# A change to a kernel

A Trainium2 kernel in raw Bass. Each change is traced through the code before it is run; then its result is given, and at the end why.

## The inputs

From the reference program:

~~~python
D_MODEL = 1024
BATCH = 1
SEQ = 256
DEPTH = 2
DEC_BATCH = 8
DEC_SEQ = 4
PAST_LEN = 1024
PAGE_SIZE = 128
N_EVEN = (DEPTH + 1) // 2
N_ODD = DEPTH // 2
HD_A = 64
D_A = D_MODEL // 2
H_A = D_A // HD_A
MOBA_BLOCK = 256
MOBA_TOPK = 3
Q_CHUNK = 16
N_BUCKETS = 32
MAX_DISTANCE = 128
C_CONV = D_MODEL // 2
CONV_W = 31
D_IN_EVEN = 3 * D_A + 2 * C_CONV
D_MIX_EVEN = D_A + C_CONV
D_GM = D_MODEL
GM_CHUNK = 128
G_C = 8
CG = D_GM // G_C
N_MEM = 256
H_X = 4
HD_X = D_MODEL // H_X
N_EXPERTS = 16
N_GROUPS = 4
EPG = N_EXPERTS // N_GROUPS
TOP_K = 2
D_FF = 512
ALPHA = (2 * DEPTH) ** 0.25
BETA = (8 * DEPTH) ** -0.25
LN_EPS = 1e-5
kernel_name = 'hybrid_moba_conv_gmlp_moe_decoder_step'
~~~

The reference program's inputs, by name, type and shape:

~~~text
x_prompt: float32 [1, 256, 1024]
x_sample: float32 [8, 4, 1024]
cache_k: float32 [1, 80, 128, 8, 64]
cache_v: float32 [1, 80, 128, 8, 64]
state_conv: float32 [1, 8, 30, 512]
cache_mem_k: float32 [2, 8, 256, 4, 256]
cache_mem_v: float32 [2, 8, 256, 4, 256]
page_table: int32 [8, 8]
mem_prompt: float32 [1, 256, 1024]
rel_bias: float32 [32, 8]
w_in_even: float32 [1, 1024, 2560]
conv_w: float32 [1, 31, 512]
conv_b: float32 [1, 512]
conv_ln_g: float32 [1, 512]
conv_ln_b: float32 [1, 512]
w_out_even: float32 [1, 1024, 1024]
w_in_odd: float32 [1, 1024, 2048]
sgu_ln_g: float32 [1, 1024]
sgu_ln_b: float32 [1, 1024]
sgu_w: float32 [1, 8, 128, 128]
sgu_b: float32 [1, 8, 128]
w_out_odd: float32 [1, 1024, 1024]
w_xq: float32 [2, 1024, 1024]
w_xkv: float32 [2, 1024, 2048]
w_xo: float32 [2, 1024, 1024]
w_router: float32 [1024, 16]
router_bias: float32 [16]
w_exp_gate: float32 [2, 16, 1024, 512]
w_exp_up: float32 [2, 16, 1024, 512]
w_exp_down: float32 [2, 16, 512, 1024]
ln_g: float32 [2, 3, 1024]
ln_b: float32 [2, 3, 1024]
~~~

## The kernel

This version passes the check below. Parts that the changes do not touch are left out, as marked.

~~~python
from contextlib import ExitStack
import numpy as np
import concourse.bass as bass
from concourse import mybir
ALU = mybir.AluOpType
ACT = mybir.ActivationFunctionType
X = mybir.AxisListType.X
F32 = mybir.dt.float32
I32 = mybir.dt.int32
P = 128
D = 1024
SEQ = 256
DB, DS = 8, 4
NTOK = SEQ + DB * DS
S0 = SEQ
DEPTH = 2
# ... lines 17 to 20 left out
CC, CW = 512, 31
NB_BUCKET, MAXDIST = 32, 128
NMEM, HX, HDX = 256, 4, 256
NE, NG, EPG, DFF = 16, 4, 4, 512
FT = D // P
ALPHA = (2 * DEPTH) ** 0.25
EPS = 1e-5
NEG = -1e30
# ... lines 29 to 38 stand in the diff
    n = np.maximum(n, 0)
    half = NB_BUCKET // 2
    nf = np.maximum(n, 1).astype(np.float32)
# ... lines 42 to 44 left out
def shape_constants():
    c = np.zeros((P, NCONST), np.float32)
    c[:, C_ID:C_ID + P] = np.eye(P)
    row = np.arange(P)
    b4, q = row // 32, row % 4
    for g in range(2):
        for b in range(DB):
            for j in range(DS):
                seen = (b == 4 * g + b4) & (j <= q)
                c[:, C_OWN + 32 * g + 4 * b + j] = np.where(seen, 0.0, NEG)
    c[:, C_IDX:C_IDX + 4] = np.arange(1, 5)
# ... lines 56 to 61 stand in the diff
        t[32 * j + bucket(n)[n >= 0], T_OH4 + np.arange(380)[n >= 0]] = 1
        k = np.arange(PAST)
        t[32 * j + bucket(PAST + j - k), T_OHS + k] = 1
# ... lines 65 to 74 stand in the diff
        u += [("K", 4 * g + b) for b in range(4)] + [("V", 4 * g + b) for b in range(4)]
    for l in range(DEPTH):
# ... lines 77 to 85 left out
def tile_order():
    t = []
    def add(stage, n, owners):
        t.extend((stage, i, owners[i % len(owners)]) for i in range(n))
# ... lines 90 to 114 left out
    for l in range(DEPTH):
# ... lines 116 to 137 left out
        for b in range(4, 8):
            add(f"xkt{l}{b}", 4, "vs")
        add(f"xspt{l}1", 1, "v")
        add(f"xo{l}", 8, "v")
# ... lines 142 to 155 stand in the diff
    return t
PTPO = [("pt", 0), ("pt", 1), ("pt", 2), ("pt", 3), ("po", 0), ("pt", 4), ("pt", 5), ("po", 1),
        ("pt", 6), ("pt", 7), ("po", 2), ("po", 3)]
XPTPO = [("xpt", 0), ("xpt", 1), ("xpo", 0), ("xpt", 2), ("xpo", 1), ("xpt", 3), ("xpo", 2), ("xpo", 3)]
# ... lines 160 to 166 stand in the diff
    UIDX = {u: i for i, u in enumerate(units)}
    tiles = tile_order()
    TIDX = {(s, i): n for n, (s, i, _) in enumerate(tiles)}
    OWNER = [o for _, _, o in tiles]
    CUM = {"v": [0], "s": [0]}
# ... lines 172 to 174 left out
    with ExitStack() as ctx:
        def sb(name, shape, dt=F32):
            return ctx.enter_context(nc.sbuf_tensor(name, shape, dt))
        def sem(name):
            return ctx.enter_context(nc.semaphore(name))
        ring = sb("ring", [P, SLOTS, UNIT])
        xT = sb("xT", [P, FT, NTOK])
        zT = sb("zT", [P, FT, NTOK])
        mixT = sb("mixT", [P, FT, NTOK])
        qT = sb("qT", [P, FT, NTOK])
# ... lines 185 to 198 stand in the diff
        psN = ctx.enter_context(nc.psum_tensor("psN", [P, 512], F32))
        psV = ctx.enter_context(nc.psum_tensor("psV", [P, 512], F32))
        def view(off, *shape):
            n = int(np.prod(shape))
            v = arena[:, off:off + n]
            if len(shape) == 2:
                return v.rearrange("p (a b) -> p a b", b=shape[1])
            if len(shape) == 3:
                return v.rearrange("p (a b c) -> p a b c", b=shape[1], c=shape[2])
            return v
        ident = cst[:, C_ID:C_ID + P]
# ... lines 210 to 218 left out
        xtok = view(7168, 3, 1024)
# ... lines 220 to 225 left out
        SBIAS = view(15160, 1024)
        OBIAS = view(16184, 2, 32)
# ... lines 228 to 233 stand in the diff
        XPTS = view(512, 2, 128)
# ... lines 235 to 238 left out
        XPT = view(10240, 2, 512)
# ... lines 240 to 251 stand in the diff
        WLD = view(12800, 8, 128)
        BSG = view(13824, 8, 128)
        WBD = arena[0:32, 14848:15104].rearrange("p (g t) -> p g t", g=8)
# ... lines 255 to 258 left out
        acc_full = sem("acc_full")
        emptied = {"v": sem("emptied_by_dve"), "s": sem("emptied_by_act")}
# ... lines 261 to 266 left out
        in_misc = sem("in_router_bias")
        in_pages = sem("in_pages")
        ones_set = sem("ones_set")
# ... lines 270 to 282 left out
        squared = sem("squared")
        std_ready = sem("std_ready")
        scaled = sem("scaled")
        x_ready = sem("x_ready")
# ... lines 287 to 292 left out
        sq_v = sem("v_squared")
        std_v = sem("v_std")
        scl_v = sem("v_scaled")
# ... lines 296 to 305 stand in the diff
        w_masked = sem("w_masked")
        mixed = sem("mixed")
        out_even = sem("out_even")
        out_mem = sem("out_mem")
# ... lines 310 to 316 stand in the diff
            eng.wait_ge(acc_full, TIDX[stage, i] + 1)
        def bank_free(pe, stage, i):
            n = TIDX[stage, i] - NACC
            if n >= 0:
                o = OWNER[n]
                pe.wait_ge(emptied[o], CUM[o][n + 1])
        def evacuated(eng, stage, i):
            n = TIDX[stage, i]
            eng.wait_ge(emptied[OWNER[n]], CUM[OWNER[n]][n + 1])
        def owned(who, stage, n):
            return [i for i in range(n) if OWNER[TIDX[stage, i]] == who]
        def slot(u):
            return ring[:, u % SLOTS, :]
# ... lines 330 to 334 left out
        def arrived(eng, u, more=0):
            eng.wait_ge(unit_in[u % SLOTS], LANDED[u] + more)
        def xr(nth):
            return 8 * (nth + 1)
        READER = {("in_even", 0): ("q", 3), ("in_even", 1): ("k", 3), ("in_even", 2): ("v", 2),
# ... lines 340 to 344 left out
        for l in range(DEPTH):
            for n in range(2):
                READER["out", l, n] = (f"o{l}", 4 * n + 3)
                READER["xq", l, n] = (f"xq{l}", 4 * n + 3)
# ... lines 349 to 362 stand in the diff
        block = ctx.enter_context(nc.Block())
        @block.sync
        def _(sp):
            sp.dma_start(xtok[:, 0:2, :], x_prompt[0].rearrange("(t p) d -> p t d", p=P)).then_inc(in_x, 16)
            sp.dma_start(xtok[0:32, 2, :], x_sample.rearrange("b s d -> (b s) d")).then_inc(in_x, 16)
            sp.dma_start(pages[:, :], page_table.rearrange("(a b) n -> a (b n)", a=1)).then_inc(in_pages, 16)
            def mat(w, n):
                return w[:, 512 * n:512 * n + 512].rearrange("(k p) n -> p k n", p=P)
            def load(u, dst8):
# ... lines 372 to 395 left out
                sp.dma_start(dst8, src).then_inc(s, 16)
            u = 0
            while u < len(units):
                if units[u][0] == "K" and units[u][1] == 0:
                    sp.wait_ge(in_pages, 16)
# ... lines 401 to 405 left out
                l = units[u][1]
                def expert_pair(i, first):
                    for j in range(6):
# ... lines 409 to 415 stand in the diff
                        sp.dma_start(slot(u + j).rearrange("p (k n) -> p k n", k=k),
                                     w[l, bass.ds(e, 1)].rearrange("a (k p) n -> p (a k) n", p=P))\
# ... lines 418 to 423 left out
        def _(pe):
            def mm(out, lhsT, rhs, first, last):
                return pe.matmul(out, lhsT, rhs, start=first, stop=last)
            def project(stage, u, rhs, j0, ready=None, cols=NTOK):
                W = slot(u).rearrange("p (k n) -> p k n", k=8)
                arrived(pe, u)
                for j in range(4):
                    bank_free(pe, stage, j0 + j)
                    for k in range(8):
                        if ready and j == 0:
# ... lines 434 to 444 stand in the diff
            for i in range(8):
                bank_free(pe, "x", i)
# ... lines 447 to 449 left out
                last.then_inc(acc_full, 1)
# ... lines 451 to 454 left out
            last.then_inc(acc_full, 1)
# ... lines 456 to 458 left out
            last.then_inc(acc_full, 1)
# ... lines 460 to 483 left out
            W = slot(2).rearrange("p (k n) -> p k n", k=8)
# ... lines 485 to 532 left out
            def sample_values(g):
# ... lines 534 to 545 left out
                for b4 in range(4):
                    b = 4 * g + b4
                    u = UIDX["V", b]
                    V = slot(u).rearrange("p (k n) -> p k n", k=8)
# ... lines 550 to 589 left out
            mean_tile("cmean", mixT[:, 4:8, :], ones_c, 4, lambda k: pe.wait_ge(conv_step, 8 * (CW - 1) + 2 * k + 2))
            mean_tile("cvar", zT, ones_c, 4, lambda k: pe.wait_ge(sq_c, 1))
            sample_values(1)
            def cross(l):
                nth = 3 * l + 1
                u0 = UIDX["xkv", l, 0]
                def mem_keys(i):
                    u = u0 + i // 2
                    W = slot(u).rearrange("p (k n) -> p k n", k=8)
                    arrived(pe, u)
                    bank_free(pe, f"mk{l}", i)
                    for c in range(2):
                        j = 2 * (i % 2) + c
                        for k in range(8):
# ... lines 604 to 617 stand in the diff
                    mem_keys(i)
                for i in range(4):
                    n, t = i // 2, i % 2
                    u = u0 + 2 + n
                    W = slot(u).rearrange("p (k n) -> p k n", k=8)
# ... lines 623 to 626 left out
                    last.then_inc(acc_full, 1)
# ... lines 628 to 665 left out
                def values(g):
# ... lines 667 to 674 left out
                    for b4 in range(4):
                        b = 4 * g + b4
                        u = UIDX["mem", l, b]
                        V = slot(u).rearrange("p (c t n) -> p c t n", c=2, n=1024)[:, 1]
# ... lines 679 to 687 left out
                for s, i in XPTPO:
# ... lines 689 to 703 left out
                    last.then_inc(acc_full, 1)
# ... lines 705 to 709 left out
                for i in range(4):
# ... lines 711 to 718 stand in the diff
                    a = min(P * t, NTOK - P)
                    for k in range(8):
                        if t == 0:
# ... lines 722 to 786 stand in the diff
                        for g in range(4):
                            last = pe.transpose(ACC("wm", i)[:, P * g:P * g + P], WLD[:, 4 * i + g, :], ident)
                        last.then_inc(acc_full, 1)
                    for i in range(6):
                        t, half = i // 2, i % 2
                        n = P if t < 2 else 32
                        bank_free(pe, "vtok", i)
                        for f in range(4):
                            if i < 2:
                                pe.wait_ge(vn_ready, 4 * half + f + 1)
                            last = pe.transpose(ACC("vtok", i)[0:n, P * f:P * f + P],
                                                vT[:, 4 * half + f, P * t:P * t + n], ident)
                        last.then_inc(acc_full, 1)
# ... lines 800 to 821 left out
            for i in range(6):
                t, half = i // 2, i % 2
# ... lines 824 to 828 left out
        def evac(eng, who, stage, n, body):
            for i in owned(who, stage, n):
                full(eng, stage, i)
                body(i, ACC(stage, i)).then_inc(emptied[who], 1)
# ... lines 833 to 840 left out
        def common(eng, who, between=lambda: None):
            copy, scale = copier(eng, who), scaler(eng, who)
# ... lines 843 to 859 left out
            return dict(
# ... lines 861 to 877 left out
                mktok=lambda l: evac(eng, who, f"mktok{l}", 4, lambda i, a: copy(
# ... lines 879 to 885 stand in the diff
                    ytok[0:rows(i // 2), i // 2, 512 * (i % 2):512 * (i % 2) + 512], a[0:rows(i // 2), :])),
            )
        def ptpo(eng, who, table, l=None):
            copy = copier(eng, who)
            for s, i in table:
                stage = s if l is None else f"{s}{l}"
# ... lines 892 to 909 left out
        def _(dve):
            steps = [0]
            def link(ins):
                steps[0] += 1
                ins.then_inc(dve_step, 1)
                dve.wait_ge(dve_step, steps[0])
            taps = [(w, f, part) for w in range(CW) for f in range(4) for part in range(2)]
            def conv_taps(n):
                for _ in range(min(n, len(taps) - done[0])):
# ... lines 919 to 922 left out
                    if w:
                        dve.wait_ge(conv_step, done[0] - 7)
                        ins = dve.scalar_tensor_tensor(out=y, in0=u, scalar=tap, in1=y, op0=ALU.mult, op1=ALU.add)
# ... lines 926 to 928 left out
                    done[0] += 1
# ... lines 930 to 936 stand in the diff
            dve.tensor_copy(parT[:, :, :], ACC("par", 0)[:, 0:112].rearrange("p (f c) -> p f c", f=8)).then_inc(emptied["v"], 1)
            full(dve, "cpar", 0)
            dve.tensor_copy(cparT[:, :, :], ACC("cpar", 0)[:, 0:136].rearrange("p (f c) -> p f c", f=4)).then_inc(emptied["v"], 1)
# ... lines 940 to 1028 left out
            def center(stage, zz, n, done, step):
                full(dve, stage, 0)
                m = ACC(stage, 0)[:, 0:NTOK].unsqueeze(1).to_broadcast([P, step, NTOK])
                for c in range(0, n, step):
                    ins = dve.tensor_tensor(zz[:, c:c + step, :], zz[:, c:c + step, :], m, ALU.subtract)
# ... lines 1034 to 1062 left out
            for l in range(DEPTH):
# ... lines 1064 to 1114 left out
                def mem_softmax(g):
                    dve.wait_ge(xk_read, 8 * l + 4 * g + 4)
                    link(dve.tensor_reduce(st[:, 64:65], psS[:, 0, 0:256], X, ALU.max))
                    dve.tensor_scalar(st[:, 65 + g:66 + g], st[:, 64:65], -1.0, None, ALU.mult).then_inc(negmax, 1)
                    dve.wait_ge(exp_done, ex + g + 1)
                    link(dve.reciprocal(st[:, 70:71], st[:, 68 + g:69 + g]))
                    dve.tensor_scalar(XP[:, g, :], XP[:, g, :], st[:, 70:71], None, ALU.mult).then_inc(probs, 1)
# ... lines 1122 to 1129 left out
                dve.tensor_copy(mixT[:, :, S0:NTOK].rearrange("p f (b q) -> p f b q", q=4),
                                psV[:, 0:256].rearrange("p (b f q) -> p f b q", b=8, f=8)).then_inc(smp_read, 1)
                residual(f"xo{l}")
                evacuated(dve, f"xo{l}", 7)
# ... lines 1134 to 1142 stand in the diff
                                       rbias[:, :].unsqueeze(1).to_broadcast([P, 3, NE]), ALU.add))
                s3 = sel.rearrange("p (g e) -> p g e", e=4)
# ... lines 1145 to 1165 left out
                link(dve.tensor_tensor(top.rearrange("p (g e) -> p g e", e=4), top.rearrange("p (g e) -> p g e", e=4),
                                       best.unsqueeze(2).to_broadcast([P, 12, 4]), ALU.mult))
# ... lines 1168 to 1203 stand in the diff
        @block.scalar
        def _(act):
            cm = common(act, "s")
            act.dma_start(cst[:, :], const).then_inc(in_const, 16)
            act.dma_start(tab, table).then_inc(in_const, 16)
            act.dma_start(prow[0:6, :], ln_g.rearrange("l k d -> (l k) d")).then_inc(in_rows, 16)
            act.dma_start(prow[6:12, :], ln_b.rearrange("l k d -> (l k) d")).then_inc(in_rows, 16)
# ... lines 1211 to 1281 left out
            for l in range(DEPTH):
# ... lines 1283 to 1308 left out
                for h in range(4):
# ... lines 1310 to 1314 left out
                    ins.then_inc(emptied["s"], 1)
                for b in range(4):
                    cm["xkt"](l, b)
                def mem_softmax(g):
                    act.wait_ge(negmax, nm + 4 + g + 1)
                    act.activation(XP[:, g, :], psS[:, 0, 0:256], ACT.Exp, bias=st[:, 65 + g:66 + g],
                                   accum_out=st[:, 68 + g:69 + g]).then_inc(exp_done, 1)
# ... lines 1322 to 1327 left out
                finish(3 * l + 1)
# ... lines 1329 to 1342 stand in the diff
        @block.gpsimd
        def _(pool):
# ... lines 1345 to 1361 left out
            for l in range(DEPTH):
# ... lines 1363 to 1372 left out
                    evacuated(pool, f"mv{l}", i), evacuated(pool, f"mktok{l}", i)
# ... lines 1374 to 1381 stand in the diff
                    pool.dma_start(WLD, sgu_w[0].rearrange("g t s -> t g s")).then_inc(g_in, 16)
                    pool.dma_start(BSG, sgu_b.rearrange("a g t -> a (g t)").to_broadcast([P, D])
# ... lines 1384 to 1401 left out
            pool.wait_ge(out_mem, 32 * DEPTH)
# ... lines 1403 to 1409 left out
def kernel(**inputs):
    import numpy as _np
    import concourse.bacc as _bacc
# ... lines 1413 to 1419 stand in the diff
        arrays[f"in_{name}"] = a
        args.append(nc.dram_tensor(f"in_{name}", a.shape, _mybir.dt.from_np(a.dtype), kind="ExternalInput").ap())
    for i, shape in enumerate(_OUTS):
        args.append(nc.dram_tensor(f"out_{i}", shape, _mybir.dt.float32, kind="ExternalOutput").ap())
# ... lines 1424 to 1426 left out
~~~

## The check

Each version is built for the chip and then run in the instruction-level simulator with its race detector on. The run must end, and the outputs must be finite and agree with the reference within bounds. A version can fail by a data race, a semaphore race, a deadlock, NaN or inf, wrong values, a read of memory that it has not written, or a refusal by the build. The simulator fills memory that was never written with NaN and refuses most reads of bytes that still belong to an earlier tile.

## Change 1, to the kernel above

~~~diff
--- before.py
+++ after.py
@@ -29,10 +29,13 @@
 MOBA = 256
 NBLK = PAST // MOBA
 SLOTS = 6
+ADDED = 2 + 8 * NE
 UNIT = 8 * 512
 NACC = 4
 C_ID, C_OWN, C_IDX, C_FIRST, C_TRI = 0, 128, 192, 196, 200
-NCONST = 216
+C_BEFORE, C_SLOT, C_ONCE = 216, 344, 664
+NCONST = 712
+CAP = 64
 T_OH4, T_OHS = 0, 380
 NTABLE = 380 + PAST + DB * DS
 def bucket(n):
@@ -56,6 +59,10 @@
     c[:, C_FIRST:C_FIRST + 4] = np.arange(4, 0, -1)
     e = np.arange(4)
     c[:, C_TRI:C_TRI + 16] = (e[None, :] < e[:, None]).astype(np.float32).reshape(-1)
+    c[:, C_BEFORE:C_BEFORE + P] = row[:, None] < row[None, :]
+    c[:, C_SLOT:C_SLOT + 320] = np.arange(320)
+    c[:, C_ONCE:C_ONCE + 48] = 1
+    c[:P - 32, C_ONCE + 32:C_ONCE + 48] = 0
     t = np.zeros((P, NTABLE), np.float32)
     for j in range(4):
         n = np.arange(380) - 252 + 128 - j
@@ -65,10 +72,7 @@
         for b in range(DB):
             for i in range(j + 1):
                 t[32 * j + bucket(np.array(j - i)), T_OHS + PAST + 4 * b + i] = 1
-    sel = np.zeros((NE, NE, P), np.float32)
-    for i in range(NE):
-        sel[i, i] = 1
-    return c, t, sel.reshape(NE, NE * P)
+    return c, t
 def unit_order():
     u = [("in_even", n) for n in (0, 1, 2, 4, 3)]
     for g in range(2):
@@ -142,14 +146,8 @@
         add(f"mean{3 * l + 1}", 1, "v")
         add(f"var{3 * l + 1}", 1, "v")
         add(f"router{l}", 1, "s")
-        add(f"combT{l}", 1, "v")
-        add(f"cb{l}", 16, "vs")
-        for e in range(NE):
-            for j in range(4):
-                t.append((f"moe{l}", 16 * e + 2 * j, "s"))
-                t.append((f"moe{l}", 16 * e + 2 * j + 1, "v"))
-            for j in range(8):
-                t.append((f"moe{l}", 16 * e + 8 + j, "v"))
+        add(f"xtok{l}", 6, "vs")
+        add(f"rank{l}", 1, "v")
         add(f"mean{3 * l + 2}", 1, "v")
         add(f"var{3 * l + 2}", 1, "v")
     add("y", 6, "vs")
@@ -160,7 +158,7 @@
 def build(nc, x_prompt, x_sample, cache_k, cache_v, state_conv, cache_mem_k, cache_mem_v, page_table,
           mem_prompt, rel_bias, w_in_even, conv_w, conv_b, conv_ln_g, conv_ln_b, w_out_even, w_in_odd,
           sgu_ln_g, sgu_ln_b, sgu_w, sgu_b, w_out_odd, w_xq, w_xkv, w_xo, w_router, router_bias,
-          w_exp_gate, w_exp_up, w_exp_down, ln_g, ln_b, const, table, selrow,
+          w_exp_gate, w_exp_up, w_exp_down, ln_g, ln_b, const, table,
           y_prompt, y_sample, new_k_prompt, new_v_prompt, new_k_sample, new_v_sample,
           new_conv_prompt, new_conv_sample, new_mem_k, new_mem_v, new_gmlp_v):
     units = unit_order()
@@ -185,14 +183,13 @@
         arena = sb("arena", [P, 17408])
         cst = sb("cst", [P, NCONST])
         ones_d = sb("ones_d", [P, P])
-        ones_c = sb("ones_c", [P, P])
         parT = sb("parT", [P, FT, 14])
         cparT = sb("cparT", [P, 4, 34])
         wrt = sb("wrt", [P, FT, NE])
         rbias = sb("rbias", [P, NE])
         rs = sb("rs", [P, NTOK])
         std = sb("std", [P, NTOK])
-        st = sb("st", [P, 256])
+        st = sb("st", [P, 112])
         pages = sb("pages", [1, DB * NPAGE], I32)
         acc = ctx.enter_context(nc.psum_tensor("acc", [P, NACC, 512], F32))
         psS = ctx.enter_context(nc.psum_tensor("psS", [P, 2, 512], F32))
@@ -228,6 +225,8 @@
         PTP = view(16248, 2, 384)
         RB4 = view(17016, 32)
         SBL = view(17048, 128)
+        ucmp = view(17048, 4, 32)
+        ones_c = view(17176, P)
         ktok = zT[:, 0:6, :].rearrange("p a b -> p (a b)")[:, 0:1536].rearrange("p (a b) -> p a b", b=512)
         memT = view(0, 8, 256)
         XP = view(0, 2, 256)
@@ -240,12 +239,25 @@
         QX = arena[:, 11264:13312].rearrange("p (b f m) -> p b f m", f=8, m=32)
         MKT = view(13312, 2, 8, 256)
         memtok = view(13312, 2, 1024)
-        CB = view(0, NE, NTOK)
-        H = view(4608, 2, 4, NTOK)
-        SG = view(6912, 2, 4, NTOK)
-        UPC = view(9216, 2, NTOK)
-        combT = arena[0:NE, 9792:9792 + NTOK]
-        SEL = arena[0:NE, 10080:10080 + NE * P].rearrange("p (e m) -> p e m", e=NE)
+        XTOK = view(0, 3, 1024)
+        XE = view(3072, 8, CAP)
+        G = view(3584, 3, CAP)
+        GW = view(3776, 3, CAP)
+        GO = view(3968, 3, CAP)
+        GWO = view(4160, 3, CAP)
+        GT = view(4352, NTOK)
+        SG = view(4640, 4, CAP)
+        H = view(4896, 4, CAP)
+        YE = view(5152, 1024)
+        RANK = view(6176, 3, 17)
+        COMB = view(6228, 3, 17)
+        MASK = view(6280, 3, NE)
+        CNT = view(6328, NE)
+        MORE = view(6344, NE)
+        SCAN = view(6360, NE)
+        ones = view(6408, P)
+        MOREI = arena[:, 6376:6392].bitcast(I32)
+        BASEI = arena[:, 6392:6408].bitcast(I32)
         RT = arena[:, 12128:12128 + 672]
         vT = view(0, 8, NTOK)
         gvtok = view(2304, 3, 1024)
@@ -296,10 +308,28 @@
         vn_ready = sem("v_ready")
         mem_in = sem("mem_in")
         qx_ready = sem("qx_ready")
-        sel_in = sem("sel_in")
         comb_ready = sem("comb_ready")
-        z_init = sem("z_init")
-        h_ready = sem("h_ready")
+        ranks_ready = sem("ranks_ready")
+        expert_used = sem("expert_used")
+        class Item:
+            def __init__(self, tag):
+                self.plain = sem(f"{tag}_plain")
+                self.onehot = sem(f"{tag}_onehot")
+                self.gathered = sem(f"{tag}_gathered")
+                self.xe_act = sem(f"{tag}_xe_act")
+                self.xe_dve = sem(f"{tag}_xe_dve")
+                self.turned = sem(f"{tag}_turned")
+                self.gt = sem(f"{tag}_gt")
+                self.gate_up = sem(f"{tag}_gate_up")
+                self.silu = sem(f"{tag}_silu")
+                self.h = sem(f"{tag}_h")
+                self.down = sem(f"{tag}_down")
+                self.y_act = sem(f"{tag}_y_act")
+                self.y_dve = sem(f"{tag}_y_dve")
+                self.spread = sem(f"{tag}_spread")
+                self.added = sem(f"{tag}_added")
+        first = Item("first")
+        more = [Item(f"more{l}") for l in range(DEPTH)]
         g_in = sem("gmlp_in")
         wbd_zero = sem("wbd_zero")
         wbd_in = sem("wbd_in")
@@ -310,7 +340,6 @@
         out_rest = sem("out_rest")
         kt_read = sem("kt_read")
         xk_read = sem("xk_read")
-        ucmp = sb("ucmp", [P, 4, 32])
         def ACC(stage, i):
             return acc[:, TIDX[stage, i] % NACC, :]
         def full(eng, stage, i):
@@ -349,14 +378,15 @@
                 READER["xo", l, n] = (f"xo{l}", 4 * n + 3)
                 READER["xkv", l, n] = (f"mk{l}", 2 * n + 1)
                 READER["xkv", l, 2 + n] = (f"mv{l}", 2 * n + 1)
-            for e in range(NE):
-                for n, t in enumerate((6, 7, 15)):
-                    READER["moe", l, 3 * e + n] = (f"moe{l}", 16 * e + t)
+            for n in range(3):
+                READER["moe", l, 3 * (NE - 1) + n] = (f"mean{3 * l + 2}", 0)
         def slot_free(sp, u):
             if u < SLOTS:
                 return
             k = units[u - SLOTS]
-            if k[0] in ("V", "mem"):
+            if k[0] == "moe" and k[2] < 3 * (NE - 1):
+                sp.wait_ge(expert_used, NE * k[1] + k[2] // 3 + 2)
+            elif k[0] in ("V", "mem"):
                 sp.wait_ge(values_used, 1 + (k[1] if k[0] == "V" else DB * (1 + k[1]) + k[2]))
             else:
                 sp.wait_ge(acc_full, TIDX[READER[k]] + 1)
@@ -409,7 +439,7 @@
                         if first:
                             slot_free(sp, u + j)
                         else:
-                            sp.wait_ge(acc_full, TIDX[READER[units[u + j]]] + 1 - 32 + 32 * i)
+                            sp.wait_ge(expert_used, NE * l + j // 3 + 2 * i)
                         e = 2 * i + j // 3
                         w = (w_exp_gate, w_exp_up, w_exp_down)[j % 3]
                         k = 8 if j % 3 < 2 else 4
@@ -434,11 +464,11 @@
                             ready(k)
                         last = mm(ACC(stage, j0 + j)[:, 0:cols], W[:, k, P * j:P * j + P], rhs[:, k, :], k == 0, k == 7)
                     last.then_inc(acc_full, 1)
-            def mean_tile(stage, zz, ones, n, ready):
+            def mean_tile(stage, zz, w1, n, ready):
                 bank_free(pe, stage, 0)
                 for k in range(n):
                     ready(k)
-                    last = mm(ACC(stage, 0)[:, 0:NTOK], ones[:, :], zz[:, k, :], k == 0, k == n - 1)
+                    last = mm(ACC(stage, 0)[:, 0:NTOK], w1, zz[:, k, :], k == 0, k == n - 1)
                 last.then_inc(acc_full, 1)
             pe.wait_ge(in_const, 32)
             pe.wait_ge(in_x, 32)
@@ -604,14 +634,14 @@
                             last = mm(ACC(f"mk{l}", i)[:, 256 * c:256 * c + 256], W[:, k, P * j:P * j + P],
                                       memT[:, k, :], k == 0, k == 7)
                     last.then_inc(acc_full, 1)
-                mean_tile(f"mean{3 * l}", zT, ones_d, 8, lambda k: evacuated(pe, f"o{l}", k))
+                mean_tile(f"mean{3 * l}", zT, ones_d[:, :], 8, lambda k: evacuated(pe, f"o{l}", k))
                 pe.wait_ge(mem_in, 16 * (l + 1))
                 for i in range(8):
                     bank_free(pe, f"memT{l}", i)
                     for t in range(2):
                         last = pe.transpose(ACC(f"memT{l}", i)[:, P * t:P * t + P], memtok[:, t, P * i:P * i + P], ident)
                     last.then_inc(acc_full, 1)
-                mean_tile(f"var{3 * l}", mixT, ones_d, 8, lambda k: pe.wait_ge(squared, 4 * 3 * l + k // 2 + 1))
+                mean_tile(f"var{3 * l}", mixT, ones_d[:, :], 8, lambda k: pe.wait_ge(squared, 4 * 3 * l + k // 2 + 1))
                 for i in range(8):
                     evacuated(pe, f"memT{l}", i)
                 for i in range(4):
@@ -711,8 +741,51 @@
                     evacuated(pe, f"xpo{l}", i)
                 for n in range(2):
                     project(f"xo{l}", UIDX["xo", l, n], mixT, 4 * n)
-                mean_tile(f"mean{nth}", zT, ones_d, 8, lambda k: evacuated(pe, f"xo{l}", k))
-                mean_tile(f"var{nth}", mixT, ones_d, 8, lambda k: pe.wait_ge(squared, 4 * nth + k // 2 + 1))
+                mean_tile(f"mean{nth}", zT, ones_d[:, :], 8, lambda k: evacuated(pe, f"xo{l}", k))
+                mean_tile(f"var{nth}", mixT, ones_d[:, :], 8, lambda k: pe.wait_ge(squared, 4 * nth + k // 2 + 1))
+            def expert_chunk(S, n, W, g, gw, zfree, started=None, ahead=0):
+                Wg, Wu, Wd, ug, uu, ud = W
+                pe.wait_ge(S.onehot, n + 1 + ahead)
+                for half in range(2):
+                    for f in range(4):
+                        if half and f == 3:
+                            zfree(0)
+                        for t in range(3):
+                            k = 4 * half + f
+                            last = mm((psN, psV)[half][:, CAP * f:CAP * f + CAP], XTOK[:, t, P * k:P * k + P], g[:, t, :], t == 0, t == 2)
+                            if started and half == 0 and f == 0 and t == 0:
+                                last.then_inc(started, 1)
+                    last.then_inc(S.gathered, 1)
+                for t in (2, 0, 1):
+                    a = min(P * t, NTOK - P)
+                    last = pe.transpose(acc[0:CAP, 2, a:a + P], gw[:, t, :], ident)
+                last.then_inc(S.turned, 1)
+                ug()
+                for j in range(4):
+                    if j >= 2:
+                        pe.wait_ge(S.h, 4 * n + j - 1)
+                    for c, w in enumerate((Wg, Wu)):
+                        if j == 0 and c == 1:
+                            uu()
+                        for k in range(8):
+                            if j == 0 and c == 0 and k % 4 == 0:
+                                pe.wait_ge((S.xe_act, S.xe_dve)[k // 4], n + 1)
+                            last = mm(psS[:, j % 2, CAP * c:CAP * c + CAP], w[:, k, P * j:P * j + P], XE[:, k, :], k == 0, k == 7)
+                        last.then_inc(S.gate_up, 1)
+                ud()
+                for half, ks in ((0, (0, 1, 2)), (1, (0, 1, 2)), (0, (3,)), (1, (3,))):
+                    for k in ks:
+                        if half == 0:
+                            pe.wait_ge(S.h, 4 * n + k + 1)
+                        last = mm(acc[0:CAP, half, :], H[:, k, :], Wd[:, k, 512 * half:512 * half + 512], k == 0, k == 3)
+                    if ks == (3,):
+                        last.then_inc(S.down, 1)
+                pe.wait_ge(S.gt, n + 1)
+                for m in range(8):
+                    if m % 4 == 0:
+                        pe.wait_ge(S.y_act if m == 0 else S.y_dve, n + 1)
+                    zfree(m)
+                    mm(acc[:, 2 + m % 2, 0:NTOK], YE[0:CAP, P * m:P * m + P], GT[0:CAP, :], True, True).then_inc(S.spread, 1)
             def experts(l):
                 bank_free(pe, f"router{l}", 0)
                 for t in range(3):
@@ -722,65 +795,56 @@
                             pe.wait_ge(x_ready, xr(3 * l) + k + 1)
                         last = mm(ACC(f"router{l}", 0)[:, NE * t:NE * t + NE], xT[:, k, a:a + P], wrt[:, k, :], k == 0, k == 7)
                 last.then_inc(acc_full, 1)
+                for i in range(6):
+                    t, half = i // 2, i % 2
+                    a = min(P * t, NTOK - P)
+                    bank_free(pe, f"xtok{l}", i)
+                    for f in range(4):
+                        last = pe.transpose(ACC(f"xtok{l}", i)[:, P * f:P * f + P], xT[:, 4 * half + f, a:a + P], ident)
+                    last.then_inc(acc_full, 1)
                 pe.wait_ge(comb_ready, l + 1)
-                bank_free(pe, f"combT{l}", 0)
-                for t in range(3):
-                    a = min(P * t, NTOK - P)
-                    last = pe.transpose(ACC(f"combT{l}", 0)[0:NE, a:a + P], RT[:, 16 * t:16 * t + 16], ident)
+                bank_free(pe, f"rank{l}", 0)
+                R = ACC(f"rank{l}", 0)
+                for t in range(4):
+                    for s_ in range(min(t + 1, 3)):
+                        last = mm(R[:, NE * t:NE * t + NE], cst[:, C_BEFORE:C_BEFORE + P] if s_ == t else ones,
+                                  MASK[:, s_, :], s_ == 0, s_ == min(t, 2))
                 last.then_inc(acc_full, 1)
-                pe.wait_ge(sel_in, 16 * (l + 1))
-                evacuated(pe, f"combT{l}", 0)
-                for e in range(NE):
-                    bank_free(pe, f"cb{l}", e)
-                    mm(ACC(f"cb{l}", e)[:, 0:NTOK], SEL[:, e, :], combT, True, True).then_inc(acc_full, 1)
-                for e in range(NE):
-                    evacuated(pe, f"cb{l}", e)
-                t0 = TIDX[f"moe{l}", 0]
+                for i in range(6):
+                    evacuated(pe, f"xtok{l}", i)
+                evacuated(pe, f"rank{l}", 0)
                 u0 = UIDX["moe", l, 0]
+                A = ADDED * l
                 with pe.Fori(0, NE // 2) as i:
-                    def free(n):
-                        if n < NACC:
-                            pe.wait_ge(emptied["v"], CUM["v"][t0] - (NACC - 1 - n) + 24 * i)
-                        else:
-                            o = OWNER[t0 + n - NACC]
-                            pe.wait_ge(emptied[o], CUM[o][t0 + n - NACC + 1] + (24 if o == "v" else 8) * i)
-                    def bank(n):
-                        return acc[:, (t0 + n) % NACC, 0:NTOK]
                     for e in range(2):
-                        Wg = slot(u0 + 3 * e).rearrange("p (k n) -> p k n", k=8)
-                        Wu = slot(u0 + 3 * e + 1).rearrange("p (k n) -> p k n", k=8)
-                        Wd = slot(u0 + 3 * e + 2).rearrange("p (k n) -> p k n", k=4)
-                        arrived(pe, u0 + 3 * e, 16 * i)
-                        for j in range(4):
-                            for c, W in enumerate((Wg, Wu)):
-                                n = 16 * e + 2 * j + c
-                                free(n)
-                                if j == 0 and c == 1:
-                                    arrived(pe, u0 + 3 * e + 1, 16 * i)
-                                for k in range(8):
-                                    last = mm(bank(n), W[:, k, P * j:P * j + P], xT[:, k, :], k == 0, k == 7)
-                                last.then_inc(acc_full, 1)
-                        arrived(pe, u0 + 3 * e + 2, 16 * i)
-                        for j in range(8):
-                            n = 16 * e + 8 + j
-                            free(n)
-                            for k in range(4):
-                                if j == 0:
-                                    pe.wait_ge(h_ready, 4 * NE * l + 4 * e + k + 1 + 8 * i)
-                                last = mm(bank(n), Wd[:, k, P * j:P * j + P], H[:, e, k, :], k == 0, k == 3)
-                            last.then_inc(acc_full, 1)
+                        n = 2 * i + e
+                        u = u0 + 3 * e
+                        W = [slot(u + j).rearrange("p (k n) -> p k n", k=(8, 8, 4)[j]) for j in range(3)]
+                        here = [lambda j=j: arrived(pe, u + j, 16 * i) for j in range(3)]
+                        expert_chunk(first, NE * l + n, W + here, G, GW,
+                                     lambda m: pe.wait_ge(first.added, A + 8 * n + m + 1), expert_used, l)
+                        extra = pe.value_load(MOREI[0:1, bass.ds(n, 1)], min_val=0, max_val=4)
+                        with pe.If(extra > 0):
+                            before = pe.value_load(BASEI[0:1, bass.ds(n, 1)], min_val=0, max_val=4 * NE)
+                            with pe.Fori(0, extra) as c:
+                                k = before + c
+                                nothing = [lambda: None] * 3
+                                expert_chunk(more[l], k, W + nothing, GO, GWO,
+                                             lambda m: pe.wait_ge(more[l].added, 8 * k + m - 1) if m >= 2
+                                             else pe.wait_ge(first.added, A + 8 * n + 10))
+                                pe.wait_ge(more[l].added, 8 * k + 8)
                 nth = 3 * l + 2
-                last_moe = 16 * NE - 8
-                mean_tile(f"mean{nth}", zT, ones_d, 8, lambda k: evacuated(pe, f"moe{l}", last_moe + k))
-                mean_tile(f"var{nth}", mixT, ones_d, 8, lambda k: pe.wait_ge(squared, 4 * nth + k // 2 + 1))
+                pe.wait_ge(first.added, A + ADDED)
+                mean_tile(f"mean{nth}", zT, ones_d[:, :], 8, lambda k: None)
+                mean_tile(f"var{nth}", mixT, ones_d[:, :], 8, lambda k: pe.wait_ge(squared, 4 * nth + k // 2 + 1))
             for l in range(DEPTH):
                 if l:
                     for n in range(2):
                         project("u", UIDX["in_odd", n], xT, 4 * n, lambda k: pe.wait_ge(x_ready, xr(2)))
                     for n in range(2):
                         project("vv", UIDX["in_odd", 2 + n], xT, 4 * n)
-                    mean_tile("vmean", vT, ones_d, 8, lambda k: evacuated(pe, "vv", k))
-                    mean_tile("vvar", mixT, ones_d, 8, lambda k: pe.wait_ge(sq_v, k // 2 + 1))
+                    mean_tile("vmean", vT, ones_d[:, :], 8, lambda k: evacuated(pe, "vv", k))
+                    mean_tile("vvar", mixT, ones_d[:, :], 8, lambda k: pe.wait_ge(sq_v, k // 2 + 1))
                     pe.wait_ge(w_masked, 1)
                     for i in range(2):
                         bank_free(pe, "wm", i)
@@ -879,7 +943,8 @@
                     mktok[:, i // 2, 512 * (i % 2):512 * (i % 2) + 512], a)),
                 xq=lambda l: evac(eng, who, f"xq{l}", 8, lambda i, a: scale(qT[:, i, :], a[:, 0:NTOK], HDX ** -0.5)),
                 xkt=xkt,
-                cb=lambda l: evac(eng, who, f"cb{l}", 16, lambda i, a: copy(CB[:, i, :], a[:, 0:NTOK])),
+                xtok=lambda l: evac(eng, who, f"xtok{l}", 6, lambda i, a: copy(
+                    XTOK[:, i // 2, 512 * (i % 2):512 * (i % 2) + 512], a)),
                 vtok=lambda: evac(eng, who, "vtok", 6, lambda i, a: copy(
                     gvtok[0:rows(i // 2), i // 2, 512 * (i % 2):512 * (i % 2) + 512], a[0:rows(i // 2), :])),
                 y=lambda: evac(eng, who, "y", 6, lambda i, a: copy(
@@ -930,7 +995,7 @@
             done = [0]
             cm = common(dve, "v", lambda: conv_taps(8))
             dve.memset(ones_d[:, :], 1.0 / D).then_inc(ones_set, 1)
-            dve.memset(ones_c[:, :], 1.0 / CC).then_inc(ones_set, 1)
+            dve.memset(ones_c, 1.0 / CC).then_inc(ones_set, 1)
             dve.memset(RB4, 0.0).then_inc(rb_zero, 1)
             cm["x"]()
             full(dve, "par", 0)
@@ -1134,9 +1199,9 @@
                 center(f"mean{3 * l + 1}", zT, 8, centered, 2)
                 normalise(3 * l + 1)
                 evacuated(dve, f"router{l}", 0)
+                dve.wait_ge(in_misc, 16)
                 sc, sel, cmp_ = RT[:, 48:96], RT[:, 96:144], RT[:, 144:336]
                 eq = RT[:, 336:528]
-                comb = RT[:, 0:48]
                 top, gsc, v, best = RT[:, 528:576], RT[:, 576:588], RT[:, 588:600], RT[:, 600:612]
                 mx, tmp = RT[:, 612:615], RT[:, 616:664]
                 link(dve.tensor_tensor(sel.rearrange("p (t e) -> p t e", t=3), sc.rearrange("p (t e) -> p t e", t=3),
@@ -1168,36 +1233,65 @@
                 link(dve.tensor_tensor(tmp, sc, top, ALU.mult))
                 link(dve.tensor_reduce(mx, tmp.rearrange("p (t e) -> p t e", t=3), X, ALU.add))
                 link(dve.reciprocal(mx, mx))
-                dve.tensor_tensor(comb.rearrange("p (t e) -> p t e", t=3), tmp.rearrange("p (t e) -> p t e", t=3),
-                                  mx.unsqueeze(2).to_broadcast([P, 3, NE]), ALU.mult).then_inc(comb_ready, 1)
-                dve.wait_ge(x_ready, xr(3 * l + 1))
-                dve.tensor_scalar(zT[:, :, :], xT[:, :, :], ALPHA, None, ALU.mult).then_inc(z_init, 1)
-                evac(dve, "v", f"combT{l}", 1, lambda i, a: dve.tensor_copy(combT, a[0:NE, 0:NTOK]))
-                cm["cb"](l)
-                dve.wait_ge(z_init, l + 1)
-                for i in owned("s", f"cb{l}", 16):
-                    evacuated(dve, f"cb{l}", i)
-                for i in owned("v", f"cb{l}", 16):
-                    evacuated(dve, f"cb{l}", i)
-                t0 = TIDX[f"moe{l}", 0]
-                v0 = CUM["v"][t0]
+                dve.wait_ge(out_mem, 32 * (l + 1))
+                once = cst[:, C_ONCE:C_ONCE + 48].rearrange("p (t e) -> p t e", t=3)
+                link(dve.memset(ones, 1.0))
+                dve.tensor_tensor(MASK, top.rearrange("p (t e) -> p t e", t=3), once, ALU.mult).then_inc(comb_ready, 1)
+                dve.memset(RANK[:, :, NE:], 0.0)
+                dve.memset(COMB[:, :, NE:], 0.0)
+                dve.tensor_tensor(COMB[:, :, 0:NE], tmp.rearrange("p (t e) -> p t e", t=3),
+                                  mx.unsqueeze(2).to_broadcast([P, 3, NE]), ALU.mult)
+                cm["xtok"](l)
+                for half in range(2):
+                    dve.tensor_scalar(zT[:, 4 * half:4 * half + 4, :], xT[:, 4 * half:4 * half + 4, :], ALPHA, None, ALU.mult)\
+                        .then_inc(first.added, 1)
+                full(dve, f"rank{l}", 0)
+                R = ACC(f"rank{l}", 0)
+                dve.wait_ge(comb_ready, l + 1)
+                link(dve.tensor_copy(CNT, R[:, 48:64]))
+                dve.scalar_tensor_tensor(out=RANK[:, :, 0:NE], in0=R[:, 0:48].rearrange("p (t e) -> p t e", t=3), scalar=1.0,
+                                         in1=MASK, op0=ALU.add, op1=ALU.mult).then_inc(emptied["v"], 1)
+                evacuated(dve, f"rank{l}", 0)
+                link(dve.tensor_scalar(RANK[:, :, 0:NE], RANK[:, :, 0:NE], -1.0, None, ALU.add))
+                link(dve.tensor_scalar(MORE, CNT, CAP + 0.5, None, ALU.is_gt))
+                for c in range(2, 5):
+                    link(dve.scalar_tensor_tensor(out=MORE, in0=CNT, scalar=CAP * c + 0.5, in1=MORE, op0=ALU.is_gt, op1=ALU.add))
+                link(dve.tensor_tensor_scan(SCAN, ones[:, 0:NE], MORE, 0.0, ALU.mult, ALU.add))
+                link(dve.tensor_tensor(SCAN, SCAN, MORE, ALU.subtract))
+                dve.tensor_copy(MOREI, MORE)
+                dve.tensor_copy(BASEI, SCAN).then_inc(ranks_ready, 1)
+                def chunk(S, n, between):
+                    dve.wait_ge(S.gathered, 2 * n + 2)
+                    dve.tensor_copy(XE[:, 4:8, :], psV[:, 0:4 * CAP].rearrange("p (f m) -> p f m", f=4)).then_inc(S.xe_dve, 1)
+                    for j in range(4):
+                        dve.wait_ge(S.gate_up, 8 * n + 2 * j + 2)
+                        dve.wait_ge(S.silu, 4 * n + j + 1)
+                        dve.tensor_tensor(H[:, j, :], SG[:, j, :], psS[:, j % 2, CAP:2 * CAP], ALU.mult).then_inc(S.h, 1)
+                    between()
+                    dve.wait_ge(S.down, 2 * n + 2)
+                    dve.tensor_copy(YE[0:CAP, 512:1024], acc[0:CAP, 1, :]).then_inc(S.y_dve, 1)
+                    for m in range(8):
+                        dve.wait_ge(S.spread, 8 * n + m + 1)
+                        dve.tensor_tensor(zT[:, m, :], zT[:, m, :], acc[:, 2 + m % 2, 0:NTOK], ALU.add).then_inc(S.added, 1)
+                def onehot_pair(S, n, g, gw, e, slots):
+                    w = [P, 3, CAP]
+                    dve.tensor_tensor(g, slots.unsqueeze(1).to_broadcast(w),
+                                      RANK[:, :, bass.ds(e, 1)].to_broadcast(w), ALU.is_equal).then_inc(S.plain, 1)
+                    dve.wait_ge(S.plain, n + 1)
+                    dve.tensor_tensor(gw, g, COMB[:, :, bass.ds(e, 1)].to_broadcast(w), ALU.mult).then_inc(S.onehot, 1)
+                dve.wait_ge(ranks_ready, l + 1)
+                onehot_pair(first, (NE + 1) * l, G, GW, 0, cst[:, C_SLOT:C_SLOT + CAP])
                 with dve.Fori(0, NE // 2) as i:
                     for e in range(2):
-                        for j in range(4):
-                            n = 16 * e + 2 * j + 1
-                            dve.wait_ge(acc_full, t0 + n + 1 + 32 * i)
-                            dve.tensor_tensor(UPC[:, j % 2, :], acc[:, (t0 + n) % NACC, 0:NTOK],
-                                              CB[:, bass.ds(2 * i + e, 1), :].rearrange("p a n -> p (a n)"), ALU.mult)\
-                                .then_inc(emptied["v"], 1)
-                            dve.wait_ge(emptied["v"], v0 + 12 * e + j + 1 + 24 * i)
-                            dve.wait_ge(emptied["s"], CUM["s"][t0] + 4 * e + j + 1 + 8 * i)
-                            dve.tensor_tensor(H[:, e, j, :], UPC[:, j % 2, :], SG[:, e, j, :], ALU.mult).then_inc(h_ready, 1)
-                        for j in range(8):
-                            n = 16 * e + 8 + j
-                            dve.wait_ge(acc_full, t0 + n + 1 + 32 * i)
-                            dve.tensor_tensor(zT[:, j, :], zT[:, j, :], acc[:, (t0 + n) % NACC, 0:NTOK], ALU.add)\
-                                .then_inc(emptied["v"], 1)
-                evacuated(dve, f"moe{l}", 16 * NE - 1)
+                        n = 2 * i + e
+                        chunk(first, NE * l + n, lambda: onehot_pair(first, (NE + 1) * l + n + 1, G, GW, n + 1, cst[:, C_SLOT:C_SLOT + CAP]))
+                        extra = dve.value_load(MOREI[0:1, bass.ds(n, 1)], min_val=0, max_val=4)
+                        with dve.If(extra > 0):
+                            before = dve.value_load(BASEI[0:1, bass.ds(n, 1)], min_val=0, max_val=4 * NE)
+                            with dve.Fori(0, extra) as c:
+                                onehot_pair(more[l], before + c, GO, GWO, n, cst[:, bass.ds(C_SLOT + CAP + CAP * c, CAP)])
+                                chunk(more[l], before + c, lambda: None)
+                dve.wait_ge(first.added, ADDED * (l + 1))
                 center(f"mean{3 * l + 2}", zT, 8, centered, 2)
                 normalise(3 * l + 2)
             cm["y"]()
@@ -1329,14 +1423,27 @@
                 full(act, f"router{l}", 0)
                 act.activation(RT[:, 48:96], ACC(f"router{l}", 0)[:, 0:48], ACT.Sigmoid)\
                     .then_inc(emptied["s"], 1)
-                cm["cb"](l)
-                t0 = TIDX[f"moe{l}", 0]
+                cm["xtok"](l)
+                def chunk(S, n):
+                    act.wait_ge(S.gathered, 2 * n + 1)
+                    act.activation(XE[:, 0:4, :], psN[:, 0:4 * CAP].rearrange("p (f m) -> p f m", f=4), ACT.Copy).then_inc(S.xe_act, 1)
+                    act.wait_ge(S.turned, n + 1)
+                    act.activation(GT[0:CAP, :], acc[0:CAP, 2, 0:NTOK], ACT.Copy).then_inc(S.gt, 1)
+                    for j in range(4):
+                        act.wait_ge(S.gate_up, 8 * n + 2 * j + 1)
+                        act.activation(SG[:, j, :], psS[:, j % 2, 0:CAP], ACT.Silu).then_inc(S.silu, 1)
+                    act.wait_ge(S.down, 2 * n + 1)
+                    act.activation(YE[0:CAP, 0:512], acc[0:CAP, 0, :], ACT.Copy).then_inc(S.y_act, 1)
+                act.wait_ge(ranks_ready, l + 1)
                 with act.Fori(0, NE // 2) as i:
                     for e in range(2):
-                        for j in range(4):
-                            n = 16 * e + 2 * j
-                            act.wait_ge(acc_full, t0 + n + 1 + 32 * i)
-                            act.activation(SG[:, e, j, :], acc[:, (t0 + n) % NACC, 0:NTOK], ACT.Silu).then_inc(emptied["s"], 1)
+                        n = 2 * i + e
+                        chunk(first, NE * l + n)
+                        extra = act.value_load(MOREI[0:1, bass.ds(n, 1)], min_val=0, max_val=4)
+                        with act.If(extra > 0):
+                            before = act.value_load(BASEI[0:1, bass.ds(n, 1)], min_val=0, max_val=4 * NE)
+                            with act.Fori(0, extra) as c:
+                                chunk(more[l], before + c)
                 squares(3 * l + 2)
                 finish(3 * l + 2)
             cm["y"]()
@@ -1374,8 +1481,6 @@
                 pool.dma_start(new_mem_v[l, 0].rearrange("(t p) h d -> p t (h d)", p=P), mvtok).then_inc(out_mem, 16)
                 pool.dma_start(new_mem_k[l, 0].rearrange("(t p) h d -> p t (h d)", p=P), mktok).then_inc(out_mem, 16)
                 pool.wait_ge(smp_read, 3 + l)
-                pool.wait_ge(out_mem, 32 * (l + 1))
-                pool.dma_start(SEL, selrow.rearrange("a (e m) -> a e m", e=NE)).then_inc(sel_in, 16)
                 if l == 0:
                     pool.memset(WBD, 0.0).then_inc(wbd_zero, 1)
                     pool.wait_ge(wbd_zero, 1)
@@ -1413,7 +1518,7 @@
     from concourse import mybir as _mybir
     from concourse.bass_utils import run_bass_kernel_spmd as _run
     nc = _bacc.Bacc("TRN2", target_bir_lowering=False, num_devices=1)
-    consts = dict(zip(("const", "table", "selrow"), shape_constants()))
+    consts = dict(zip(("const", "table"), shape_constants()))
     arrays, args = {}, []
     for name in _INS + list(consts):
         a = _np.ascontiguousarray(inputs[name] if name in inputs else consts[name])
~~~

### Trace

1. Hunks in order.
   - Constants: `ADDED = 130`, `CAP = 64`, `NCONST` 216→712. `selrow` goes.
   - Tile order: `combT`, `cb` and `moe` tiles become six `xtok` tiles and one `rank` tile.
   - Buffers: `st` 256→112 columns; `ones_c` and `ucmp` move into `arena`; new views span 0..6536.
   - Semaphores: `first`, `more[l]`, `ranks_ready`, `expert_used`.
   - SP: slot reuse waits on `expert_used`.
   - PE: `expert_chunk` uses psN, psV, psS and acc banks 0-3, with optional extra chunks under `If`/`Fori`.
   - DVE: ranks, one-hots, H, YE, zT adds. ACT: XE, GT, SG, YE.
   - Pool: the `out_mem` wait and the SEL load are removed; DVE now waits `out_mem`.

2. Space. The allocations, in 4-byte columns:
   - ring 24576; xT, zT, mixT, qT 9216; arena 17408
   - cst 712; ones_d 128; parT 112; cparT 136; wrt 128
   - rbias 16; rs and std 576; st 112; pages 64 (8 × 1024/128)

   The sum is 53184 columns, or 212736 bytes. The Trainium skill's SBUF page gives about 208 KiB usable, so only about 100 bytes remain. It fits if the shown list is complete.

3. Arena layout. XTOK 0..3072, XE ..3584, G ..3776, GW ..3968, GO ..4160, GWO ..4352, GT ..4640, SG ..4896, H ..5152, YE ..6176, RANK ..6227, COMB 6228..6279, MASK 6280..6328, CNT ..6344, MORE ..6360, SCAN ..6376, MOREI ..6392, BASEI ..6408, ones ..6536. No two overlap. `ones_c` is 17176..17304, inside 17408. `ucmp` shares 17048..17176 with SBL; the lines using SBL are left out, so that lifetime stays open.

4. Rank arithmetic. Tile 2 starts at token 160, so its rows 0..95 repeat tile 1; `c[:P - 32, C_ONCE + 32:...] = 0` masks exactly 96 rows. The matmul with `C_BEFORE` counts earlier rows and `ones` adds earlier tiles. For t=3, s_ runs 0..2 and gives full counts with stop at `min(t, 2)`. Then (rank+1)·MASK−1 is −1 for unselected tokens. With 288 tokens, thresholds 64.5, 128.5, 192.5 and 256.5 give at most four extras. The last slot slice ends at 64+192+64=320. Values agree.

5. One-hot counts. Each layer makes 17 pairs: one before the loop and one per expert. For l=1, n=0, PE calls with n=16 and ahead=1, waiting 18; DVE's pair index 17 produces count 18. At the last expert the pair reads column 16, which the two pad memsets wrote. Is G overwritten while PE reads it? DVE has waited `gate_up` 8n+8, after PE's gathers and transposes. TensorE matmuls complete in program order, so that is closed.

6. `first.added`. The two alpha multiplies give A+2. For n=0, `zfree(0)` waits A+1 and `zfree(7)` waits A+8, the latter met by six adds. For n=8, `zfree(0)` waits A+65, the previous chunk's m=6 add, the last use of bank 2. `zfree(1)` waits A+66, the m=7 add on bank 3. For n=15 the last add reaches A+130. Layer 1 starts at 130. No cycle appears.

7. Extra chunks. For m<2 PE waits A+8n+10, meaning all ordinary adds are done; for m=2 it waits `8k+1`, the m=0 add. After the chunk it waits 8k+8. All three engines load MOREI/BASEI; ACT waits `ranks_ready`, and PE's first `onehot` wait follows DVE's own wait on it. These loads are ordered.

8. Ring. For i=0, expert 2 reusing expert 0's slots through `slot_free` needs 16l+2 starts. Inside the loop, i=1, j=0 needs 16l+2, the start of expert 1; i=7, j=5 needs 16l+15, the start of expert 15 being count 16, while the slot is expert 13's and expert 14 starts at 15. The first matmul of a chunk needs no new weights, so this neither races nor deadlocks.

9. Reads of old bytes. DVE dropped its `x_ready` wait before the alpha multiply; its `xtok` evacuations need PE transposes of all xT, which follow the router's `x_ready` waits. That closes it. ACT's XTOK writes of tiles 1 and 3 and Pool's WLD/BSG loads no longer follow `out_mem`; where `mktok` and `mvtok` lie is left out, so nothing is charged.

10. psN and psV. Four gather groups share one bank, but each finishes before the next starts, so cleared bits harm nothing. `gathered` comes at the end of each half: ACT reads psN while PE writes psV. The transpose uses acc bank 2, and PE then moves to psS. Down halves use banks 0 and 1, and the spread alternates 2 and 3. Each phase is apart by bank from the one before it; the transpose and the even spreads share bank 2, where PE waits for `S.gt` first.

11. psS is different. PE writes `psS[:, j % 2, CAP * c:CAP * c + CAP]` for c=0 and c=1, with `S.gate_up` incremented after each. ACT waits `8 * n + 2 * j + 1` and reads `psS[:, j % 2, 0:CAP]`. Trip n=0, j=0: count 1 comes after the gate group; ACT starts Silu on bank 0 columns 0..63 while PE issues eight up matmuls into bank 0 columns 64..127. Does anything hold PE? At j=0, c=1 only `uu()`, the weight arrival, which may be met already; at j=1 nothing. At j=2 the wait is `S.h` 4n+1, before c=0 only. Middle n=8, j=2 waits gate_up 69 and shows the same overlap; so does n=15, j=3 in bank 1. Bytes are disjoint, but bank and all quadrants are the same.

12. The PSUM page of the Trainium skill says a TensorE write and a ScalarE read of one bank and quadrant at once raise `PSUM_COLLISION`, even on disjoint columns, and that ordering must be by bank. Here nothing orders the up matmuls with Silu. DVE's later read waits for both `gate_up` 2j+2 and `silu`, and PE returns to that bank only after `h`, so only this pair collides.

13. Weighing. Counts, values and layout close. The unordered Silu read beside the up projection recurs in every expert, and is the finding met first. SBL against `ucmp` and the `mktok` placement stay unseen. A checker that compares only bytes would let step 11 through, which leaves real room for a pass. The forecast is a PSUM bank conflict.

Verdict before the run: it fails with a data race (chance of passing: 45 in 100).

### Result

The version failed with a data race.

~~~text
PsumBankConflict: PSUM bank conflict (core 0): Activation READ(psS) and the earlier PE WRITE(psS) both use PSUM bank 4, partitions 0-31, and nothing orders them: the earlier instruction is PE instruction #1829 and engine Activation is only synchronized with PE instructions through #1821.
Prior Instruction I-4508 :  PE Matmult out=[dt.float32@psS_set+64:[[1024, 128], [1, 64]]] in=[dt.float32@arena_set+3520:[[17408, 128], [1, 64]], dt.float32@ring_set+19968:[[24576, 128], [1, 128]]] start_tensor_calc=False stop_tensor_calc=True tile_size=(128, 128) tile_position=(0, 0)  update:S[first_gate_up]++1
Current Instruction I-10127 : ACT Activation wait:S[first_gate_up]>=R[Activation_tmp_10124] out=[dt.float32@arena_set+4640:[[17408, 128], [1, 64]]] in=[dt.float32@psS_set:[[1024, 128], [1, 64]], 0, 1, 0] func=ActivationFunctionType.Silu  update:S[first_silu]++1
~~~

## Trying a fix

Step 11 found this fault. PE #1829, the prior instruction, is the j=0 up matmul at `psS_set+64`. ACT's Silu reads `psS_set` after `gate_up` 8n+2j+1, so it is synchronized only through #1821, the gate. It must wait for 8n+2j+2, as DVE already does, in both ordinary and extra chunks.

~~~diff
--- before.py
+++ after.py
@@ -1431,5 +1431,5 @@
                     act.activation(GT[0:CAP, :], acc[0:CAP, 2, 0:NTOK], ACT.Copy).then_inc(S.gt, 1)
                     for j in range(4):
-                        act.wait_ge(S.gate_up, 8 * n + 2 * j + 1)
+                        act.wait_ge(S.gate_up, 8 * n + 2 * j + 2)
                         act.activation(SG[:, j, :], psS[:, j % 2, 0:CAP], ACT.Silu).then_inc(S.silu, 1)
                     act.wait_ge(S.down, 2 * n + 1)
~~~

Silu now follows both groups of its bank, and PE reuses that bank only after `S.h`, which follows Silu. The up matmuls never wait on Silu of the same j, so no cycle arises; the last count is 8n+8, which PE reaches. No space changes. The remaining risk is a later fault hidden so far: the extra chunks under `If`, the layer 1 counts, or arena lifetimes in left-out lines. The printed counts close, so a pass is favoured. Chance of passing: 77 in 100.

The patched version passed the check.

The run confirms that Silu is now ordered behind both groups of its bank and that no other fault showed in the simulator; the patched version was not run on a chip. The patch cures the fault. The one line serves the ordinary and the extra chunks, though the result does not show whether an extra chunk ran. It gives up Silu beside the up group of the same `j`, which cannot be had while both groups share a bank.

## Why change 1 failed

The rule that decides the case is that two engines' accesses to PSUM must be ordered by bank and quadrant, not by address. It comes from the message and from the Trainium skill's PSUM page.

Before the change, each `moe` tile had an ACC bank to itself. Silu read the gate's bank while the up group went to the next one, so a wait for the gate's own `acc_full` count was enough. The change put both groups into one bank of psS and kept a wait for the first group only.

On a chip. The collision arises when the accesses overlap (not run): the page says that it raises an error and mostly gives the reader wrong data.

The trace in hindsight. The forecast was right. Steps 11 and 12 decided it, naming the exact pair, the eight matmuls and the same-bank rule; their counts (69 for n=8, j=2) recount correctly.

Step 8 is false in "For i=0, expert 2": `e = 2 * i + j // 3` gives experts 0 and 1 there. Expert 2 belongs to i=1, and the non-first branch gives it 16l+2. The calls to `expert_pair` are left out.

Step 9 is false in "need PE transposes of all xT": DVE owns tiles 0, 2 and 4, so it waits through tile 4 only. The earlier router waits still cover the read.

Steps 3 and 9 left SBL against `ucmp` and the `mktok` placement open on unseen lines. The patched version keeps both, which settles them for the simulator only.

To carry over. When a change puts two matmul groups into the same bank and quadrant of PSUM, check that a read of the first group by another engine is ordered against the second group too, even at disjoint columns: either the reader waits for the second group, or PE waits for the reader before it starts that group.
